# A change to a kernel

A Trainium2 kernel in raw Bass. Each change is traced through the code before it is run; then its result is given, and at the end why.

## The inputs

From the reference program:

~~~python
D_MODEL = 1024
BATCH = 1
SEQ = 512
DEPTH = 2
N_HEADS = 16
HEAD_DIM = D_MODEL // N_HEADS
D_FF = -(-8 * D_MODEL // (3 * 256)) * 256
N_A_LAYERS = DEPTH // 2
N_B_LAYERS = DEPTH - N_A_LAYERS
BLOCK = 128
ROPE_THETA = 10000.0
NORM_EPS = 1e-6
DILATED_BRANCHES = ((128, 1), (512, 4), (2048, 16))
DEPTH_2 = 1
CHUNK = 64
D_SHORT = D_MODEL
D_CONF = D_MODEL
SHORT_K = 3
CONF_K = 31
D_FF_2 = -(-8 * D_MODEL // (3 * 256)) * 256
N_MOD = 6
EPS = 1e-6
LN_EPS = 1e-5
SPLITS = (D_SHORT, 2 * D_SHORT, 3 * D_SHORT,
          3 * D_SHORT + D_CONF, 3 * D_SHORT + 2 * D_CONF,
          3 * D_SHORT + 2 * D_CONF + D_MODEL)
D_IN = 3 * D_SHORT + 2 * D_CONF + 2 * D_MODEL
_drawn_inputs = setup_inputs
def setup_inputs(seed=0):
    out = dict(first_inputs(seed))
    for name, value in second_inputs(seed + 1).items():
        if name != "x":
            out[name + "_2"] = value
    return out
def setup_inputs(seed=0):
    import zlib
    import numpy as np
    out = dict(_drawn_inputs(seed))
    spreads = {}
    factors = {'norm_mix': 3.285,
     'norm_kv': 8.0,
     'norm_ffn': 2.92,
     'norm_final': 2.728,
     'norm_mix_g_2': 3.016,
     'conv_conf_b_2': 27.103,
     'conf_ln_g_2': 51.937,
     'conf_ln_b_2': 183.037,
     'norm_ffn_g_2': 3.701}
    for name, (base, spread) in spreads.items():
        noise = np.random.default_rng([zlib.crc32(name.encode()), seed]).standard_normal(out[name].shape)
        drawn = base * np.exp(spread * noise) if base else spread * noise
        out[name] = __import__('jax').numpy.asarray(drawn.astype(out[name].dtype))
    for name, factor in factors.items():
        out[name] = (out[name] * factor).astype(out[name].dtype)
    return out
~~~

## The kernel

This version passes the check below. Parts that the changes do not touch are left out, as marked.

~~~python
from contextlib import ExitStack
import numpy as np
import concourse.bass as bass
from concourse import mybir
F32 = mybir.dt.float32
F32R = mybir.dt.float32r
BF16 = mybir.dt.bfloat16
ALU = mybir.AluOpType
ACT = mybir.ActivationFunctionType
P = 128
SEQ = 512
D = 1024
KD = D // P
# ... lines 14 to 21 left out
EPS = 1e-6
LN_EPS = 1e-5
BLK = 128
NB = SEQ // BLK
NEG = -1e30
U_QKV = (0, 50)
# ... lines 28 to 35 left out
BANKS = 5
# ... lines 37 to 43 left out
V_MIX0, V_MIX1, V_KV, V_FFN0, V_FFN1, V_FIN, V_MIX2, V_CB, V_LG, V_LB, V_FFN2, V_FIN2, V_C, V_ADA = (
# ... lines 45 to 47 left out
V_ALL = V_CW + KD * CONF_K
# ... lines 49 to 69 left out
def wait(eng, sem, value):
    if isinstance(value, int) and value <= 0:
        return
    eng.wait_ge(sem, value)
# ... lines 74 to 77 left out
def loop(eng, lo, hi, body, peel=False):
# ... lines 79 to 83 left out
def build_program(nc, x_t, const_d, vec_d, stream, ada_w, out_t):
    with ExitStack() as ctx:
        def sb(name, shape, dt=F32, stack=ctx):
            return stack.enter_context(nc.sbuf_tensor(name, shape, dt))
        def sem(name):
            return ctx.enter_context(nc.semaphore(name))
        h = sb("h", [P, KD, SEQ])
        xh, xl = sb("xh", [P, KD, SEQ], F32R), sb("xl", [P, KD, SEQ], F32R)
        yh, yl = sb("yh", [P, KD, SEQ], F32R), sb("yl", [P, KD, SEQ], F32R)
        raw = [sb(f"raw{s}", [P, KD, P]) for s in range(2)]
        wh = [sb(f"wh{s}", [P, KD, P], F32R) for s in range(2)]
        wl = [sb(f"wl{s}", [P, KD, P], F32R) for s in range(2)]
        con = sb("con", [P, C_ALL])
        vec = sb("vec", [P, V_ALL])
        idb, maskb = sb("idb", [P, P], BF16), sb("maskb", [P, P], BF16)
        rstd = sb("rstd", [P, SEQ])
        ssum = sb("ssum", [P, SEQ])
# ... lines 101 to 103 left out
        cs = sb("cs", [P, KD])
# ... lines 105 to 115 left out
        with ExitStack() as r:
            qh, ql, kh, kl = [sb(n, [P, SEQ], F32R, r) for n in ("qh", "ql", "kh", "kl")]
            qkv = [sb(f"qkv{i}", [P, SEQ], F32, r) for i in range(3)]
            vn = sb("vn", [P, NB, P], F32, r)
            ez, sp = [sb(n, [P, BANKS, SEQ], F32, r) for n in ("ez", "sp")]
# ... lines 121 to 129 left out
        csb, sgt = sb("csb", [P, SEQ]), sb("sgt", [P, SEQ])
        cv = sb("cv", [P, PADS + SEQ])
        G = [ctx.enter_context(nc.psum_tensor(f"G{s}", [P, SEQ], F32)) for s in range(2)]
        Z = [ctx.enter_context(nc.psum_tensor(f"Z{s}", [P, SEQ], F32)) for s in range(BANKS)]
        O = ctx.enter_context(nc.psum_tensor("O", [P, SEQ], F32))
        M = Z[BANKS - 1]
        in_vec, in_con = sem("in_vec"), sem("in_con")
        in_h = [sem(f"in_h{n}") for n in range(KD)]
# ... lines 138 to 140 left out
        evac = [sem("evac0"), sem("evac1")]
        consts = sem("consts")
        cs_ready = sem("cs_ready")
        ss_clear = sem("ss_clear")
        sq_ready, sq_added = sem("sq_ready"), sem("sq_added")
# ... lines 146 to 149 left out
        rstd_ready = sem("rstd_ready")
        wide, wide_rstd, wide_ln, wide_out = sem("wide"), sem("wide_rstd"), sem("wide_ln"), sem("wide_out")
# ... lines 152 to 154 left out
        gfe_sum, gfe_ready = sem("gfe_sum"), sem("gfe_ready")
        x_hi, x_lo = sem("x_hi"), sem("x_lo")
# ... lines 157 to 162 left out
        v_tr, v_nat = sem("v_tr"), sem("v_nat")
# ... lines 164 to 184 left out
            return ap.bitcast(F32)
        def tile(buf, n):
            return buf[:, n, :] if isinstance(n, int) else buf[:, bass.ds(n, 1), :].rearrange("p a s -> p (a s)")
        def col(buf, n):
            return buf[:, n:n + 1] if isinstance(n, int) else buf[:, bass.ds(n, 1)]
        ident = con[:, C_ID:C_ID + P]
# ... lines 191 to 200 stand in the diff
                wait(eng, w_lo, 2 * (u - 1) + s + 1)
# ... lines 202 to 212 stand in the diff
                wait(eng, ada_sum, j - 1)
                src = ada_w[j] if isinstance(j, int) else ada_w[bass.ds(j, 1)].rearrange("a p k c -> (a p) k c")
                eng.dma_start(araw[s][:, :, :], src).then_inc(ada_land[s], 16)
            at = 1
            for which in range(2):
                u, j = U_FFN[which], ADA_TILES * which
                with eng.Fori(at, u) as v:
                    load(v, 0)
                    load(v, 1)
                def beside_up(w):
                    for s in range(2):
                        load(2 * w + u + s, 0)
                        load(2 * w + u + s, 1)
# ... lines 226 to 228 left out
                with eng.Fori(0, KD // 2) as w:
                    for s in range(2):
                        load(w + u, s)
# ... lines 232 to 247 left out
        def _(eng):
            def split_hi(u, s):
                if isinstance(u, int) and u >= U_END:
                    return
                wait(eng, landed[s], 16 * (u + 1))
                wait(eng, used, 2 * (u - 1) + s + 1)
                eng.activation(wh[s][:, :, :], raw[s][:, :, :], ACT.Copy).then_inc(w_hi, 1)
            def square(n, s, count, src, ready, value):
                wait_apart(eng, ready, value, passed)
                if not isinstance(count, int) or count > 1:
                    wait_apart(eng, sq_added, count - 1, passed)
                eng.activation(sq[s][:, :], tile(src, n), ACT.Square).then_inc(sq_ready, 1)
# ... lines 260 to 283 left out
            def inverse_root(idx, total, out, eps, between):
                eng.wait_ge(wide, idx + 1)
                eng.activation(between[:, :], total[:, :], ACT.Ln, bias=epsc[:, eps:eps + 1],
                               scale=1.0 / D).then_inc(wide_ln, 1)
                eng.wait_ge(wide_ln, idx + 1)
                eng.activation(out[:, :], between[:, :], ACT.Exp, scale=-0.5).then_inc(wide_rstd, 1)
            def attention(layer):
                base = PAIRS * layer
                def slot(i, par, gemm=True, attn=True):
# ... lines 293 to 301 left out
                    def sticks_a(banks):
                        for c in banks:
                            eng.wait_ge(z_done, BANKS * a + c + 1)
                            eng.activation(stay[:, c, :], Z[c][:, :], ACT.Sigmoid, scale=-1.0).then_inc(stay_ready, 1)
                            eng.activation(ez[:, c, :], Z[c][:, :], ACT.Sigmoid).then_inc(take_ready, 1)
                    def exp_b(hh):
                        eng.wait_ge(zneg, 2 * a + hh + 1)
                        for b in range(NB):
# ... lines 310 to 312 left out
                            eng.activation(ez[:, c, o:o + w], sp[:, c, o:o + w], ACT.Exp, bias=small[:, at + 4:at + 5],
                                           accum_out=small[:, at + 8:at + 9]).then_inc(p_exp, 1)
                    def copy_turned(c, turn):
                        eng.wait_ge(p_tr, BANKS * (gp - 1) + turn)
                        eng.activation(sp[:, c, :], Z[c][:, :], ACT.Copy).then_inc(p_cp_a, 1)
                    def copy_hi(dst, j):
                        if layer == 0:
# ... lines 320 to 323 left out
                        eng.activation(dst[:, :], qkv[j][:, :], ACT.Copy).then_inc(qk_hi, 1)
                    def values():
                        eng.wait_ge(v_tr, gp)
                        eng.activation(vn[:, :, :].rearrange("p b d -> p (b d)"), O[:, :], ACT.Copy).then_inc(v_nat, 1)
                    def out_hi():
                        wait_apart(eng, pv_done, gp, passed)
                        eng.activation(tile(yh, a), O[:, :], ACT.Copy).then_inc(o_hi, 1)
                    if layer == 0:
                        if attn:
                            sticks_a((0, 1, 2))
                            values()
                            sticks_a((3, 4))
# ... lines 336 to 341 stand in the diff
                            copy_turned(2, 3)
                            copy_turned(4, 5)
                        split(1)
                        if gemm:
                            copy_hi(kh, 1)
                        if attn:
                            out_hi()
                        split(2)
                    else:
                        if attn:
# ... lines 352 to 354 left out
                        if attn:
# ... lines 356 to 362 left out
                        if attn:
# ... lines 364 to 373 left out
            def ffn(which, hid, last):
                u, f = U_FFN[which], FT * which
                for part, nt in enumerate(PARTS):
                    with eng.Fori(u, u + nt) as v:
                        n = v - u
                        split_hi(v + 1, 0)
                        if which < 2:
                            eng.wait_ge(evac[0], v + 1)
                            eng.activation(si[:, :], gs[:, :], ACT.Silu).then_inc(silu, 1)
# ... lines 383 to 385 left out
                        else:
                            eng.wait_ge(used, 2 * v + 1)
                            eng.wait_ge(evac[1], v)
                            eng.activation(sgt[:, :], G[0][:, :], ACT.Silu).then_inc(evac[0], 1)
                            split_hi(v + 1, 1)
                            wait_apart(eng, evac[1], v + 1, passed)
                            eng.activation(tile(hid, n), csb[:, :], ACT.Copy).then_inc(a_hi, 1)
                    u, f = u + nt, f + nt
                    if part < len(PARTS) - 1:
                        with eng.Fori(u, u + KD // 2) as v:
                            split_hi(v + 1, 0)
                            split_hi(v + 1, 1)
# ... lines 398 to 400 left out
            def modulated(rnd, shift, hi):
                r = KD // 2 * rnd
                for i in range(KD // 2):
                    n = 2 * i
                    eng.wait_ge(mod_t, 2 * (r + i) + 1)
                    eng.activation(hi[:, n, :], Z[n % 4][:, :], ACT.Identity,
                                   bias=modc[:, shift + n:shift + n + 1]).then_inc(mod_hi0, 1)
                    eng.wait_ge(mod_t, 2 * (r + i) + 2)
                    wait(eng, mod_lo[1], r + i)
                    eng.activation(tmp[1][:, :], Z[1][:, :], ACT.Identity,
# ... lines 411 to 426 stand in the diff
            eng.preload_act_table_set("natural_log_exp_and_others")
            attention(1)
            residual(U_WO[1], Q_FFN1, V_FFN1)
            def last_of_first(u):
                eng.preload_act_table_set("natural_log_exp_and_others")
                eng.wait_ge(gfe_ready, 1)
                residual(u, Q_FIN, fin=True)
            ffn(1, yh, last_of_first)
            inverse_root(W_MIX2, O, O, 1, rstd)
            inverse_root(W_FIN, WF, WF, 0, csb)
            modulated(0, M_SH1, xh)
            with eng.Fori(U_CONF, U_CONF + KD) as u:
                split_hi(u + 1, 0)
                eng.wait_ge(used, 2 * u + 1)
                eng.wait_ge(evac[1], u)
                eng.activation(sgt[:, :], G[0][:, :], ACT.Sigmoid).then_inc(evac[0], 1)
                split_hi(u + 1, 1)
            with eng.Fori(0, KD // 2) as i:
                for par in range(2):
# ... lines 446 to 453 left out
                    eng.activation(csb[:, :], G[s][:, :], ACT.Copy).then_inc(evac[s], 1)
# ... lines 455 to 459 left out
            with eng.Fori(U_GA, U_GA + KD) as u:
# ... lines 461 to 463 left out
                eng.activation(sgt[:, :], G[0][:, :], ACT.Sigmoid).then_inc(evac[0], 1)
# ... lines 465 to 467 left out
            def gate_b(n):
                u, s = U_GB + n // 2, n % 2
                eng.wait_ge(used, 2 * u + s + 1)
                eng.activation(sgb[:, n, :], G[s][:, :], ACT.Sigmoid).then_inc(evac[s], 1)
# ... lines 472 to 508 left out
        def _(eng):
            def split_lo(u, s):
                if isinstance(u, int) and u >= U_END:
                    return
                eng.wait_ge(w_hi, 2 * u + s + 1)
                eng.tensor_tensor(wl[s][:, :, :], raw[s][:, :, :], f32(wh[s][:, :, :]), ALU.subtract).then_inc(w_lo, 1)
# ... lines 515 to 518 left out
            def residual(u0, gate=None, x_before=None, x2_before=None, gains=None, gains2=None, last=False):
                def pair(u):
                    for s in range(2):
# ... lines 522 to 525 left out
                        else:
                            eng.scalar_tensor_tensor(tile(h, n), G[s][:, :], col(modc, gate + n), tile(h, n),
                                                     ALU.mult, ALU.add).then_inc(evac[s], 1)
# ... lines 529 to 538 left out
            def statistic(idx, eps, between=None):
                r = idx - (idx > S_MEAN)
                eng.wait_ge(stat, idx + 1)
                eng.tensor_scalar(var4[:, :], O[:, 0:NB], 1.0 / D, eps, ALU.mult, ALU.add).then_inc(var_ready, 1)
                eng.wait_ge(root_ready, r + 1)
                eng.tensor_tensor(tmp[0][:, :].rearrange("p (b t) -> p b t", b=NB),
                                  ident.unsqueeze(1).to_broadcast([P, NB, P]),
                                  root4[:, :].unsqueeze(2).to_broadcast([P, NB, P]), ALU.mult).then_inc(diag_ready, 1)
                if between is not None:
                    split_lo(*between)
                eng.wait_ge(spread, r + 1)
                eng.tensor_copy(rstd[:, :], O[:, :]).then_inc(rstd_ready, 1)
            def attention(layer):
                base = PAIRS * layer
                def slot(i, par, gemm=True, attn=True):
                    p = 2 * i + par
                    a, gp = p - 1, p + base
                    def step(j):
                        g = 3 * par + j
                        return U_QKV[layer] + 3 * i + g // 2, g % 2
                    def split_step(j):
                        u, s = step(j)
                        split_lo(u + 1, s)
                    def project(j, split=True):
                        u, s = step(j)
                        eng.wait_ge(used, 2 * u + s + 1)
                        if j < 2:
                            wait(eng, qk_lo, 2 * gp)
                        else:
                            wait(eng, v_tr, gp)
                        if layer == 1 and j < 2:
                            scale = (HD ** -0.5, 1.0)[j]
                            for dst, at in ((qkv[j], C_COS), (tmp[j], C_SIN)):
                                mm = eng.scalar_tensor_tensor(dst[:, :], G[s][:, :], scale, con[:, at:at + SEQ], ALU.mult,
                                                              ALU.mult)
                            mm.then_inc(evac[s], 1)
                        elif j == 0:
# ... lines 576 to 582 stand in the diff
                        eng.wait_ge(stay_ready, BANKS * a + c + 1)
                        for o, w in ((0, 384), (384, 128)) if c < 2 else ((0, 256), (256, 256)) if c == 2 else ((0, SEQ),):
                            part = stay[:, c, o:o + w][:, ::-1]
                            eng.tensor_tensor_scan(part, part, ones[:, 0:1].to_broadcast([P, w]), 1.0, ALU.mult,
                                                   ALU.mult).then_inc(left, 1)
                    def take_a(c):
                        eng.wait_ge(take_ready, BANKS * a + c + 1)
                        eng.wait_ge(left, 2 * NB * a + (2, 4, 6, 7, 8)[c])
                        eng.tensor_tensor(ez[:, c, 0:SEQ - 1], ez[:, c, 0:SEQ - 1], stay[:, c, 1:SEQ],
                                          ALU.mult).then_inc(taken, 1)
                    def maxima_b(hh):
                        n = 2 * a + hh
                        for b in range(NB):
                            c, o = query_strip(hh, b)
                            w, at = BLK * (b + 1), C_COUNT + OFF_Q[b]
                            wait_apart(eng, z_done, BANKS * (gp - 1) + c + 1, passed)
                            eng.tensor_tensor_reduce(sp[:, c, o:o + w], Z[c][:, o:o + w], con[:, at:at + w], 1.0, -3e38,
                                                     ALU.add, ALU.max, small[:, 16 * hh + b:16 * hh + b + 1])\
                               .then_inc(zmax, 1)
                        eng.wait_ge(zmax, NB * n + NB)
                        eng.tensor_scalar(small[:, 16 * hh + 4:16 * hh + 8], small[:, 16 * hh:16 * hh + 4], -1.0, None,
                                          ALU.mult).then_inc(zneg, 1)
                    def normalise_b(hh):
# ... lines 606 to 610 left out
                        for b in range(NB):
                            c, o = query_strip(hh, b)
                            w, at = BLK * (b + 1), 16 * hh + 12 + b
                            eng.tensor_scalar(ez[:, c, o:o + w], ez[:, c, o:o + w], small[:, at:at + 1], None,
                                              ALU.mult).then_inc(p_norm, 1)
                    def copy_turned(c, turn):
                        eng.wait_ge(p_tr, BANKS * (gp - 1) + turn)
                        eng.tensor_copy(sp[:, c, :], Z[c][:, :]).then_inc(p_cp_d, 1)
                    def out_lo():
                        eng.wait_ge(o_hi, gp)
                        eng.tensor_tensor(tile(yl, a), O[:, :], f32(tile(yh, a)), ALU.subtract).then_inc(o_lo, 1)
                    if layer == 0:
                        if attn:
                            leave_a(0)
                            leave_a(1)
                            take_a(0)
                            leave_a(2)
                            take_a(1)
                            leave_a(3)
                            take_a(2)
# ... lines 631 to 638 stand in the diff
                        if gemm:
                            project(1)
                        if attn:
                            out_lo()
                        if gemm:
                            project(2)
                    else:
                        if attn:
                            maxima_b(0)
                            maxima_b(1)
                        if gemm:
                            project(0, False)
                        if attn:
                            normalise_b(0)
                        if gemm:
                            split_step(0)
                        if attn:
# ... lines 656 to 658 left out
                        if gemm:
                            project(1)
# ... lines 661 to 670 left out
            def ffn(which, last):
                u, f = U_FFN[which], FT * which
                for part, nt in enumerate(PARTS):
                    def hidden(v):
                        n = v - u
                        if which < 2:
                            eng.wait_ge(used, 2 * v + 1)
                            wait(eng, silu, n + f)
                            eng.tensor_tensor(gs[:, :], G[0][:, :], rstd[:, :], ALU.mult).then_inc(evac[0], 1)
# ... lines 680 to 682 left out
                            wait(eng, a_raw, n + f)
                            eng.tensor_tensor(us[:, :], G[1][:, :], rstd[:, :], ALU.mult).then_inc(evac[1], 1)
                            split_lo(v + 1, 1)
                        else:
# ... lines 687 to 690 left out
                            eng.tensor_tensor(csb[:, :], G[1][:, :], sgt[:, :], ALU.mult).then_inc(evac[1], 1)
# ... lines 692 to 699 left out
            def modulated(rnd, gm, shift, hi, lo):
                r = KD // 2 * rnd
                def scaled(bank, n):
                    eng.scalar_tensor_tensor(bank[:, :], h[:, n, :], gmc[:, gm + n:gm + n + 1], O[:, :], ALU.mult,
                                             ALU.mult).then_inc(mod_t, 1)
                def even_lo(i):
                    n = 2 * i
                    eng.wait_ge(mod_hi0, r + i + 1)
                    eng.scalar_tensor_tensor(lo[:, n, :], Z[n % 4][:, :], modc[:, shift + n:shift + n + 1],
                                             f32(hi[:, n, :]), ALU.add, ALU.subtract).then_inc(mod_lo[0], 1)
                for i in range(KD // 2):
                    wait(eng, mod_lo[0], r + i - 1)
                    scaled(Z[2 * i % 4], 2 * i)
                    if i > 0:
                        even_lo(i - 1)
                    wait(eng, mod_x1, r + i)
                    scaled(Z[1], 2 * i + 1)
                even_lo(KD // 2 - 1)
            chain = Z
            def taps(t, part, parts):
                for k in range(-(-CONF_K * part // parts), -(-CONF_K * (part + 1) // parts)):
                    total = chain[k % 2][:, :]
                    weight = col(vec, CONF_K * t + V_CW + k)
                    window = tile(cin[:, :, k:k + SEQ], t)
                    if k < 2:
                        wait(eng, tap_d, NV_OPS * t)
                        eng.tensor_scalar(total, window, weight, None, ALU.mult).then_inc(tap_d, 1)
                    else:
                        eng.wait_ge(tap_d, NV_OPS * t + k - 1)
                        eng.scalar_tensor_tensor(tile(acc, t) if k == CONF_K - 2 else total, window, weight, total,
                                                 ALU.mult, ALU.add).then_inc(tap_d, 1)
            def conv_end(t):
                eng.wait_ge(tap_d, NV_OPS * t + CONF_K)
                eng.scalar_tensor_tensor(tile(acc, t), chain[0][:, :], col(vec, V_CB + t), tile(acc, t), ALU.add,
# ... lines 734 to 752 stand in the diff
            eng.wait_ge(ada_mm, half)
            eng.tensor_tensor(modc[:, 0:half], M[:, 0:half], vec[:, V_ADA:V_ADA + half], ALU.add).then_inc(modc_ready, 1)
# ... lines 755 to 768 stand in the diff
                                  ALU.add).then_inc(modc_ready, 1)
                eng.wait_ge(modc_ready, 2)
                for at, scale, gain in ((0, M_SC1, V_MIX2), (KD, M_SC2, V_FFN2)):
                    eng.scalar_tensor_tensor(gmc[:, at:at + KD], modc[:, scale:scale + KD], 1.0, vec[:, gain:gain + KD],
                                             ALU.add, ALU.mult).then_inc(gmc_ready, 1)
                eng.wait_ge(gmc_ready, 1)
                eng.tensor_tensor(gmc[:, 0:KD], gmc[:, 0:KD], vec[:, V_FIN:V_FIN + KD], ALU.mult).then_inc(gmc_ready, 1)
                residual(u)
            ffn(1, last_of_first)
            def output(n):
                eng.scalar_tensor_tensor(tile(h, n), tile(h, n), col(vec, V_FIN + n), WF[:, :],
                                         ALU.mult, ALU.mult).then_inc(y_ready, 1)
            eng.wait_ge(gmc_ready, 3)
            eng.wait_ge(wide_rstd, W_MIX2 + 1)
            modulated(0, 0, M_SH1, xh, xl)
            eng.wait_ge(wide_rstd, W_FIN + 1)
            eng.wait_ge(padded, 2)
            def conf(t):
                for m in range(4):
# ... lines 788 to 791 left out
                    eng.tensor_tensor(tile(cin[:, :, PADC:], n), G[1][:, :], sgt[:, :], ALU.mult).then_inc(evac[1], 1)
# ... lines 793 to 799 left out
            def short(i):
                t = i + 2
                for par in range(2):
# ... lines 803 to 812 left out
                    wait(eng, s_lo, n)
                    eng.tensor_tensor(cv[:, PADS:], G[s][:, :], csb[:, :], ALU.mult).then_inc(evac[s], 1)
                    uv, sv = u, s
                    taps(t, 3 * par + 1, 6)
                    for k in range(SHORT_K):
                        weight = col(vec, SHORT_K * n + V_SW + k)
                        if k == 0:
                            eng.wait_ge(evac[sv], uv + 1)
                            eng.tensor_scalar(Z[2][:, :], cv[:, 0:SEQ], weight, None, ALU.mult).then_inc(s_tap, 1)
                        else:
                            eng.wait_ge(s_tap, SHORT_K * n + k)
                            eng.scalar_tensor_tensor((Z[2] if k == 1 else sq[1])[:, :], cv[:, k:k + SEQ], weight,
                                                     Z[2][:, :], ALU.mult, ALU.add).then_inc(s_tap, 1)
# ... lines 826 to 828 left out
                    eng.tensor_tensor(sq[0][:, :], G[s][:, :], sq[1][:, :], ALU.mult).then_inc(evac[s], 1)
# ... lines 830 to 835 left out
            with eng.Fori(0, 2) as i:
                for m in range(4):
# ... lines 838 to 844 left out
                    eng.tensor_tensor(tile(ma, n), G[1][:, :], sgt[:, :], ALU.mult).then_inc(evac[1], 1)
# ... lines 846 to 848 left out
                        conv_end(t)
            eng.wait_ge(stat, S_MEAN + 1)
            eng.tensor_scalar(tmp[0][:, :], O[:, :], 1.0 / D, None, ALU.mult).then_inc(var_ready, 1)
            eng.wait_ge(var_ready, S_MEAN + 1)
            for n in range(KD):
                eng.tensor_tensor(acc[:, n, :], acc[:, n, :], tmp[0][:, :], ALU.subtract).then_inc(centred, 1)
# ... lines 855 to 861 stand in the diff
                eng.tensor_tensor(yl[:, n, :], acc[:, n, :], f32(yh[:, n, :]), ALU.subtract).then_inc(u_lo, 1)
            ahead = 2
            for n in range(KD + ahead):
                if n < KD:
                    eng.tensor_tensor(acc[:, n, :], acc[:, n, :], rstd[:, :], ALU.mult).then_inc(ln_t, 1)
                if n == 1:
                    split_lo(U_GB + 2, 1)
                if n >= ahead:
                    ln_lo(n - ahead)
                if n - ahead == 2:
                    split_lo(U_GB + 3, 0)
                if n - ahead == 3:
                    split_lo(U_GB + 3, 1)
                if n - ahead == 6:
                    split_lo(U_CO, 0)
            split_lo(U_CO, 1)
            eng.wait_ge(evac[1], U_GB)
            def mix(u):
                for s in range(2):
                    n = 2 * (u - U_CO) + s
                    wait(eng, mix_lo, n - 1)
                    eng.wait_ge(used, 2 * u + s + 1)
                    eng.tensor_tensor(tmp[s][:, :], G[s][:, :], tile(sgb, n), ALU.mult).then_inc(evac[s], 1)
                    split_lo(u + 1, s)
                    eng.wait_ge(evac[s], u + 1)
                    eng.tensor_tensor(tmp[s][:, :], tmp[s][:, :], tile(ma, n), ALU.add).then_inc(mix_t, 1)
                    eng.wait_ge(mix_hi, n + 1)
                    eng.tensor_tensor(tile(xl, n), tmp[s][:, :], f32(tile(xh, n)), ALU.subtract).then_inc(mix_lo, 1)
# ... lines 890 to 892 left out
            eng.wait_ge(wide_rstd, W_FFN2 + 1)
            modulated(1, KD, M_SH2, yh, yl)
            ffn(2, lambda u: residual(u, gate=M_G2, last=True))
            eng.wait_ge(wide_rstd, W_OUT + 1)
            for n in range(POOL_OUT, KD):
                eng.scalar_tensor_tensor(h[:, n, :], h[:, n, :], vec[:, V_FIN2 + n:V_FIN2 + n + 1], O[:, :],
                                         ALU.mult, ALU.mult).then_inc(done_d, 1)
        @block.gpsimd
        def _(eng):
            def clear(count):
                eng.memset(ssum[:, :], 0.0).then_inc(ss_clear, 1)
                eng.wait_ge(ss_clear, count + 1)
            def add_square(s, count):
                eng.wait_ge(sq_ready, count + 1)
                wait(eng, sq_added, count)
                eng.tensor_tensor(ssum[:, :], ssum[:, :], sq[s][:, :], ALU.add).then_inc(sq_added, 1)
# ... lines 909 to 932 left out
            def inverse_root(idx, cleared):
                eng.wait_ge(var_ready, idx + 1)
                eng.tensor_tensor(root4[:, :], var4[:, :], mhalf[:, 0:1].to_broadcast([P, NB]), ALU.pow)\
                   .then_inc(root_ready, 1)
                clear(cleared)
# ... lines 938 to 970 left out
            def fold_ada(j, s):
                eng.wait_ge(ada_land[s], 8 * (j + 2 - s))
                wait(eng, ada_sum, j)
                eng.tensor_tensor(aprod[:, :, :], araw[s][:, :, :], cs[:, :].unsqueeze(2).to_broadcast([P, KD, P]),
                                  ALU.mult).then_inc(ada_fold, 1)
                for m, half in enumerate((4, 2)):
                    eng.wait_ge(ada_fold, 3 * j + m + 1)
                    eng.tensor_tensor(aprod[:, 0:half, :], aprod[:, 0:half, :], aprod[:, half:2 * half, :],
                                      ALU.add).then_inc(ada_fold, 1)
                eng.wait_ge(ada_fold, 3 * j + 3)
                wait(eng, ada_mm, j - 1)
                eng.tensor_tensor(asum[s][:, :], aprod[:, 0, :], aprod[:, 1, :], ALU.add).then_inc(ada_sum, 1)
            def ffn(which, hid_h, hid_l, rnd):
                f = FT * which
                def hidden(m, part):
                    n = m - f
                    if which < 2:
# ... lines 988 to 990 left out
                        wait(eng, a_lo, m)
                        eng.tensor_tensor(af[:, :], si[:, :], us[:, :], ALU.mult).then_inc(a_raw, 1)
# ... lines 993 to 1014 left out
                add_round(rnd, second=which == 1, but_last=which > 0)
            def split_lo(u, s):
                eng.wait_ge(w_hi, 2 * u + s + 1)
                eng.wait_ge(w_lo, 2 * u + s)
                eng.tensor_tensor(wl[s][:, :, :], raw[s][:, :, :], f32(wh[s][:, :, :]), ALU.subtract).then_inc(w_lo, 1)
            eng.memset(mhalf[:, :], -0.5).then_inc(ss_clear, 1)
# ... lines 1021 to 1040 stand in the diff
            clear_after(W_FIN, Q_FIN)
            eng.memset(cin[:, :, 0:PADC], 0.0).then_inc(padded, 1)
            eng.memset(cv[:, 0:PADS], 0.0).then_inc(padded, 1)
            modulated(0, xh, xl)
            with eng.Fori(U_CONF + 1, U_GB + 1) as u:
# ... lines 1046 to 1054 stand in the diff
            ffn(2, xh, xl, Q_OUT)
            for n in range(POOL_OUT):
                eng.wait_ge(hg_ready, n + 1)
                eng.wait_ge(wide_out, 1)
# ... lines 1059 to 1076 stand in the diff
                with eng.Fori(u0, u0 + pairs) as u:
                    for s in range(2):
                        product(u, s, src_h, src_l, ready, before, kt)
            def both(u, src_h, src_l, ready, before):
                for k in range(KD):
                    for s in range(2):
                        product(u, s, src_h, src_l, ready, before, ks=[k])
            def statistic(ready, count, total=ssum, at=0):
                eng.wait_ge(ready, count)
                for b in range(NB):
                    mm = eng.matmul(O[:, at + b:at + b + 1], total[:, BLK * b:BLK * b + BLK], ones[:, 0:1], start=True, stop=True)
                mm.then_inc(stat, 1)
            def wide_sum(out, first, count, total, last, ready, value, start=True, finish=True):
                if start:
                    eng.wait_ge(first, count)
                    eng.matmul(out[:, :], ones, total, start=True, stop=False)
                if finish:
                    eng.wait_ge(ready, value)
                    eng.matmul(out[:, :], ones, last[:, :], start=False, stop=True).then_inc(wide, 1)
            def spread_root(idx):
                eng.wait_ge(diag_ready, idx - (idx > S_MEAN) + 1)
                eng.matmul(O[:, :], ones, tmp[0][:, :], start=True, stop=True).then_inc(spread, 1)
            def attention(layer):
                base = PAIRS * layer
                x_before = 2 * KD * layer
                def slot(i, par, gemm=True, attn=True):
# ... lines 1103 to 1107 left out
                    def project(lo, hi):
                        if not gemm:
                            for m in range(lo * 14 // 24, hi * 14 // 24):
                                product(U_WO[layer], m // 7, yh, yl, o_lo, base, ks=[m % 7])
                            return
                        for j in range(3):
                            ks = range(max(lo - 8 * j, 0), min(hi - 8 * j, 8))
                            u, s = step(j)
                            if len(ks) == 0:
                                continue
                            if layer == 1 and j > 0:
                                product(u, s, x2h, x2l, x2_lo, 0, ks=ks)
                            else:
                                product(u, s, xh, xl, x_lo, x_before, ks=ks)
# ... lines 1122 to 1126 left out
                    def scores():
# ... lines 1128 to 1131 left out
                        for turn in TURNS:
                            for x, y in ((0, 0), (0, 1), (1, 0)):
                                for hh, b in enumerate(turn):
# ... lines 1135 to 1141 left out
                                    mm = eng.matmul(Z[c][:, o:o + w], st[x][rows, blk], mv[y][rows, cols], start=first,
# ... lines 1143 to 1145 left out
                                    elif x == 1 and b == 2:
                                        mm.then_inc(half_bank, 1)
                    def turn_weights(hh):
                        if layer == 0:
                            eng.wait_ge(taken, BANKS * a + 4 + hh)
# ... lines 1151 to 1153 left out
                        for b in ((1, 3, 0, 2), (2, 1, 3, 0))[hh]:
                            c, o = key_strip(hh, b)
                            for q in range(b, NB):
                                cq, oq = query_strip(hh, q)
                                at = oq + BLK * b
                                mm = eng.transpose(Z[c][:, o + BLK * (q - b):o + BLK * (q - b) + BLK],
                                                   ez[:, cq, at:at + BLK], ident)
                            if b == 3 or b == 0 or (b, hh) == (2, 1):
                                mm.then_inc(p_tr, 1)
                    def weighted():
                        eng.wait_ge(v_nat, gp)
                        for b in (3, 2, 1, 0):
# ... lines 1166 to 1171 left out
                            for hh in range(2):
                                rows = slice(HD * hh, HD * hh + HD)
                                c, o = key_strip(hh, b)
                                mm = eng.matmul(O[rows, BLK * b:SEQ], vn[:, b, rows], sp[:, c, o:o + w],
                                                start=b == 3, stop=b == 0, skip_group_check=True)
                        mm.then_inc(pv_done, 1)
                    def values():
                        u, s = step(-1)
                        eng.wait_ge(evac[s], u + 1)
                        for b in range(NB):
                            mm = eng.transpose(O[:, BLK * b:BLK * b + BLK], qkv[2][:, BLK * b:BLK * b + BLK], ident)
                        mm.then_inc(v_tr, 1)
                    if layer == 0 and attn:
                        scores()
                        project(0, 2)
                        values()
                        project(2, 10)
                        turn_weights(0)
                        project(10, 13)
                        turn_weights(1)
                        project(13, 15)
# ... lines 1193 to 1204 stand in the diff
                        values()
                        project(4, 12)
                        turn_weights(0)
                        project(12, 15)
                        turn_weights(1)
                        project(15, 17)
                        weighted()
                        project(17, 24)
                    else:
                        project(0, 8)
                        statistic(sq_added, KD * (Q_MID + 1))
                        project(8, 10)
                        spread_root(S_MID)
                        project(10, 17)
                        eng.wait_ge(modc_ready, 1)
                        project(17, 24)
                slot(0, 0, attn=False)
# ... lines 1222 to 1226 left out
            def modulation(j, s):
                eng.wait_ge(ada_sum, j + 1)
                eng.matmul(col(M, j), asum[s][:, :], ones[:, 0:1], start=True, stop=True).then_inc(ada_mm, 1)
# ... lines 1230 to 1355 left out
~~~

## The check

Each version is built for the chip and then run in the instruction-level simulator with its race detector on. The run must end, and the outputs must be finite and agree with the reference within bounds. A version can fail by a data race, a semaphore race, a deadlock, NaN or inf, wrong values, a read of memory that it has not written, or a refusal by the build. The simulator fills memory that was never written with NaN and refuses most reads of bytes that still belong to an earlier tile.

## Change 1, to the kernel above

~~~diff
--- before.py
+++ after.py
@@ -191,10 +191,12 @@
         ones = con[:, C_ONE:C_ONE + P]
         ssum2 = con[:, C_COUNT:C_COUNT + SEQ]
         Q_IN, Q_FFN0, Q_MID, Q_FFN1, Q_FIN, Q_VAR, Q_FFN2, Q_OUT = range(8)
-        S_IN, S_FFN0, S_MID, S_FFN1, S_MEAN, S_VAR = range(6)
-        W_MIX2, W_FIN, W_FFN2, W_OUT = range(4)
+        S_FFN0, S_MID, S_FFN1, S_MEAN, S_VAR = range(5)
+        W_IN, W_MIX2, W_FIN, W_FFN2, W_OUT = range(5)
         POOL_OUT = 3
         WF = Z[3]
+        FIRST_V = Z[3]
+        first_sq = [sp[:, c, :] for c in range(BANKS)] + [ez[:, c, :] for c in range(KD - BANKS)]
         @block.sync
         def _(eng):
             def load(u, s):
@@ -202,11 +204,11 @@
                 g = 2 * u + s
                 src = stream[g] if isinstance(g, int) else stream[bass.ds(g, 1)].rearrange("a p k c -> (a p) k c")
                 eng.dma_start(raw[s][:, :, :], src).then_inc(landed[s], 16)
+            load(0, 0)
             eng.dma_start(vec[:, :], vec_d).then_inc(in_vec, 16)
-            load(0, 0)
             for n in range(KD):
                 eng.dma_start(h[:, n, :], x_t[:, n, :]).then_inc(in_h[n], 16)
-                if n == 1:
+                if n == 3:
                     load(0, 1)
             eng.dma_start(con[:, :], const_d).then_inc(in_con, 16)
             def load_ada(j, s):
@@ -336,6 +338,11 @@
                         split(0)
                         if attn:
                             copy_turned(1, 1)
+                        else:
+                            eng.wait_ge(gfe_sum, 2)
+                            inverse_root(W_IN, O, rstd, 0, csb)
+                            eng.preload_act_table_set("sigmoid_and_others")
+                            eng.activation(cs[:, :], vec[:, V_C:V_C + KD], ACT.Silu).then_inc(cs_ready, 1)
                         if gemm:
                             copy_hi(qh, 0)
                         if attn:
@@ -411,16 +418,17 @@
                                    bias=modc[:, shift + n + 1:shift + n + 2]).then_inc(mod_x1, 1)
                     eng.wait_ge(mod_x1, r + i + 1)
                     eng.activation(hi[:, n + 1, :], tmp[1][:, :], ACT.Copy).then_inc(mod_hi1, 1)
+            eng.preload_act_table_set("natural_log_exp_and_others")
+            split_hi(0, 0)
             eng.wait_ge(in_vec, 16)
-            eng.activation(cs[:, :], vec[:, V_C:V_C + KD], ACT.Silu).then_inc(cs_ready, 1)
             for n in range(KD):
-                if n < 2:
-                    split_hi(0, n)
+                if n == 4:
+                    split_hi(0, 1)
                 eng.wait_ge(in_h[n], 16)
                 eng.activation(xh[:, n, :], h[:, n, :], ACT.Copy,
                                scale=vec[:, V_MIX0 + n:V_MIX0 + n + 1]).then_inc(x_hi, 1)
-                square(n, n % 2, n, h, in_h[n], 16)
-            eng.preload_act_table_set("sigmoid_and_others")
+            for n in range(KD):
+                eng.activation(first_sq[n], h[:, n, :], ACT.Square).then_inc(sq_ready, 1)
             attention(0)
             residual(U_WO[0], Q_FFN0, V_FFN0)
             ffn(0, yh, lambda u: residual(u, Q_MID, V_MIX1, V_KV))
@@ -576,7 +584,8 @@
                             eng.scalar_tensor_tensor(qkv[j][:, :], G[s][:, :], HD ** -0.5, rstd[:, :], ALU.mult,
                                                      ALU.mult).then_inc(evac[s], 1)
                         else:
-                            eng.tensor_tensor(qkv[j][:, :], G[s][:, :], rstd[:, :], ALU.mult).then_inc(evac[s], 1)
+                            bank = G[s] if attn or j < 2 else FIRST_V
+                            eng.tensor_tensor(qkv[j][:, :], bank[:, :], rstd[:, :], ALU.mult).then_inc(evac[s], 1)
                         if split:
                             split_step(j)
                     def leave_a(c):
@@ -631,8 +640,11 @@
                             take_a(3)
                             leave_a(4)
                             take_a(4)
+                        if not attn:
+                            split_step(0)
+                            eng.wait_ge(wide_rstd, W_IN + 1)
                         if gemm:
-                            project(0)
+                            project(0, attn)
                         if attn:
                             copy_turned(3, 2)
                             copy_turned(0, 4)
@@ -734,19 +746,24 @@
                                          ALU.add).then_inc(tap_d, 1)
                 eng.wait_ge(tap_d, NV_OPS * t + CONF_K + 1)
                 eng.tensor_tensor(ssum[:, :], ssum[:, :], tile(acc, t), ALU.add).then_inc(tap_d, 1)
+            split_lo(0, 0)
             for n in range(KD):
-                if n < 2:
-                    split_lo(0, n)
+                if n == 6:
+                    split_lo(0, 1)
                 operand_lo(xh, xl, n, vec[:, V_MIX0 + n:V_MIX0 + n + 1], x_hi, x_lo, n)
+            for n in range(1, KD):
+                eng.wait_ge(sq_ready, n + 1)
+                if n > 1:
+                    eng.wait_ge(sq_added, n - 1)
+                eng.tensor_tensor(ssum[:, :], first_sq[0] if n == 1 else ssum[:, :], first_sq[n],
+                                  ALU.add).then_inc(sq_added, 2 if n == KD - 1 else 1)
             eng.wait_ge(in_con, 16)
             for dst, c in ((idb, C_ID), (maskb, C_MASK)):
                 eng.tensor_copy(dst[:, :], con[:, c:c + P]).then_inc(consts, 1)
-            statistic(S_IN, EPS)
-            eng.wait_ge(rstd_ready, 1)
             attention(0)
             residual(U_WO[0], x_before=KD, gains=V_FFN0)
             statistic(S_FFN0, EPS, between=(U_FFN[0] + 1, 0))
-            eng.wait_ge(rstd_ready, 2)
+            eng.wait_ge(rstd_ready, 1)
             ffn(0, lambda u: residual(u, x_before=2 * KD, gains=V_MIX1, x2_before=0, gains2=V_KV))
             half = ADA_TILES
             eng.tensor_tensor(gfe[:, :], vec[:, V_FIN:V_FIN + KD], vec[:, V_FIN:V_FIN + KD], ALU.mult).then_inc(gfe_sum, 1)
@@ -755,14 +772,14 @@
             eng.wait_ge(gfe_sum, 4)
             eng.tensor_scalar(gfe[:, :], gfe[:, :], EPS, None, ALU.add).then_inc(gfe_sum, 1)
             statistic(S_MID, EPS)
-            eng.wait_ge(rstd_ready, 3)
+            eng.wait_ge(rstd_ready, 2)
             for at in (C_COS, C_SIN):
                 eng.tensor_tensor(con[:, at:at + SEQ], con[:, at:at + SEQ], rstd[:, :], ALU.mult).then_inc(tables, 1)
             eng.wait_ge(tables, 2)
             attention(1)
             residual(U_WO[1], x_before=3 * KD, gains=V_FFN1)
             statistic(S_FFN1, EPS, between=(U_FFN[1] + 1, 0))
-            eng.wait_ge(rstd_ready, 4)
+            eng.wait_ge(rstd_ready, 3)
             def last_of_first(u):
                 eng.wait_ge(ada_mm, 2 * half)
                 eng.tensor_tensor(modc[:, half:2 * half], M[:, half:2 * half], vec[:, V_ADA + half:V_ADA + 2 * half],
@@ -855,7 +872,7 @@
                 if n in (3, 7):
                     split_lo(U_GB + 1, n // 4)
             statistic(S_VAR, LN_EPS, between=(U_GB + 2, 0))
-            eng.wait_ge(rstd_ready, 5)
+            eng.wait_ge(rstd_ready, 4)
             eng.wait_ge(centred, KD)
             def ln_lo(n):
                 eng.wait_ge(u_hi, n + 1)
@@ -1021,20 +1038,18 @@
             eng.memset(phalf[:, :], 0.5).then_inc(gfe_sum, 1)
             eng.memset(epsc[:, 0:1], EPS).then_inc(gfe_sum, 1)
             eng.memset(epsc[:, 1:2], EPS * EPS).then_inc(gfe_sum, 1)
+            eng.wait_ge(wide, W_IN + 1)
             clear(1)
-            for n in range(KD):
-                add_square(n % 2, n)
-            inverse_root(S_IN, 2)
             attention(0)
             add_round(Q_FFN0)
-            inverse_root(S_FFN0, 3)
+            inverse_root(S_FFN0, 2)
             eng.wait_ge(cs_ready, 1)
             ffn(0, yh, yl, Q_MID)
-            inverse_root(S_MID, 4)
+            inverse_root(S_MID, 3)
             attention(1)
             add_round(Q_FFN1)
             eng.memset(ssum2, 0.0).then_inc(sq2_added, 2)
-            inverse_root(S_FFN1, 5)
+            inverse_root(S_FFN1, 4)
             eng.wait_ge(gfe_sum, 5)
             eng.tensor_tensor(gfe[:, :], gfe[:, :], phalf[:, 0:1].to_broadcast([P, KD]), ALU.pow).then_inc(gfe_ready, 1)
             ffn(1, yh, yl, Q_FIN)
@@ -1046,9 +1061,9 @@
                 for s in range(2):
                     split_lo(u, s)
             eng.wait_ge(var_ready, S_MEAN + 1)
-            clear(6)
+            clear(5)
             add_round(Q_VAR)
-            inverse_root(S_VAR, 7)
+            inverse_root(S_VAR, 6)
             add_round(Q_FFN2, but_last=True)
             clear_after(W_FFN2, Q_FFN2)
             modulated(1, yh, yl)
@@ -1059,18 +1074,20 @@
                 eng.tensor_tensor(h[:, n, :], acc[:, n, :], tmp[0][:, :], ALU.mult).then_inc(done_p, 1)
         @block.tensor
         def _(eng):
-            def product(u, s, src_h, src_l, ready, before, kt=KD, ks=None):
+            def product(u, s, src_h, src_l, ready, before, kt=KD, ks=None, bank=None):
+                total = G[s] if bank is None else bank
                 for k in (range(kt) if ks is None else ks):
                     if k == 0:
                         eng.wait_ge(w_lo, 2 * u + s + 1)
-                        wait(eng, evac[s], u)
+                        if bank is None:
+                            wait(eng, evac[s], u)
                     if ready is mod_lo:
                         eng.wait_ge(ready[k % 2], before // 2 + k // 2 + 1)
                     else:
                         eng.wait_ge(ready, before + k + 1)
-                    eng.matmul(G[s][:, :], wh[s][:, k, :], src_h[:, k, :], start=k == 0, stop=False)
-                    eng.matmul(G[s][:, :], wh[s][:, k, :], src_l[:, k, :], start=False, stop=False)
-                    mm = eng.matmul(G[s][:, :], wl[s][:, k, :], src_h[:, k, :], start=False, stop=k == kt - 1)
+                    eng.matmul(total[:, :], wh[s][:, k, :], src_h[:, k, :], start=k == 0, stop=False)
+                    eng.matmul(total[:, :], wh[s][:, k, :], src_l[:, k, :], start=False, stop=False)
+                    mm = eng.matmul(total[:, :], wl[s][:, k, :], src_h[:, k, :], start=False, stop=k == kt - 1)
                     if k == kt - 1:
                         mm.then_inc(used, 1)
             def steps(u0, pairs, src_h, src_l, ready, before, kt=KD):
@@ -1193,12 +1210,14 @@
                         weighted()
                         project(15, 24)
                     elif layer == 0:
-                        both(U_QKV[0], xh, xl, x_lo, 0)
+                        project(0, 13)
                         eng.wait_ge(in_con, 16)
+                        eng.wait_ge(sq_added, KD)
+                        eng.matmul(O[:, :], ones, ssum[:, :], start=True, stop=True).then_inc(wide, 1)
+                        project(13, 16)
+                        product(1, 0, xh, xl, x_lo, 0, bank=FIRST_V)
                         eng.wait_ge(consts, 2)
-                        statistic(sq_added, KD)
-                        spread_root(S_IN)
-                        project(16, 24)
+                        eng.wait_ge(evac[0], 2)
                     elif attn:
                         project(0, 4)
                         scores()
~~~

### Trace

1. Hunks in diff order.
 - Names: `S_IN` goes, the S indices drop by one, `W_IN`=0 shifts the W indices, `FIRST_V = Z[3]`, `first_sq` lies in `sp[0..4]` and `ez[0..2]`.
 - Sync: `load(0, 0)` first, `load(0, 1)` after h tile 3.
 - Scalar slot, layer 0 without attn: `inverse_root(W_IN, O, rstd, 0, csb)`, then Silu into `cs`.
 - Scalar start: splits move; squares go to `first_sq`.
 - Vector `project`: the `else` arm picks `G[s]` or `FIRST_V`.
 - Vector slot: `split_step(0)`, then a wait on `wide_rstd`.
 - Vector start: adds squares into `ssum`; `statistic(S_IN)` goes; the `rstd_ready` waits drop by one.
 - Pool: waits on `wide`; the first eight adds and one root go; clear counts change.
 - Tensor: `product` gains `bank`; layer 0's first slot is rewritten.

2. Start-up order. Could `split_lo(0, 1)` at n=6 hang? It needs `w_hi` 2, from Scalar's `split_hi(0, 1)` at n=4, which needs `landed[1]` 16 from the load after h tile 3. Vector at n=0..5 needs only `x_hi` progress, and Scalar does not need Vector there. `split_lo(0, 0)` needs `w_hi` 1, from the first split. No cycle.

3. Square sum. n=1 waits `sq_ready` 2 and adds `first_sq[0]` and `first_sq[1]`; `sq_added`=1. n=2 waits `sq_added` 1. n=7 waits 6 and increments by 2, giving 8 = KD. `ssum` is written by n=1 before any read, so its lost initial clear is harmless. The next round's Pool addition expects count 8, which holds.

4. Is `ssum` cleared too early? Pool waits `wide` ≥ 1 before `clear(1)`. That increment sits on the matmul reading `ssum`. `mhalf` gives `ss_clear` 1 and the clear gives 2, matching `clear(1)`. Later counts 2, 3, 4, 5, 6 follow with one clear removed. The body of `clear_after` is left out; in the old code it already did not consume one of these counts.

5. Root on Scalar. `gfe_sum` ≥ 2 covers `phalf` and `epsc[:, 0:1]`, the bias column that is read. Pool's fourth memset comes after them on each core. Ln waits `wide` 1, Exp waits `wide_ln` 1, and Vector waits `wide_rstd` 1 before reading `rstd`. `csb` is allocated after the nested stack closes, so it may alias its buffers. The first squares were fully read before `wide`, and `qkv` is written only after `wide_rstd`, so no live value is hit whichever placement holds.

6. First slot of layer 0. Tensor: `project(0, 13)` finishes q and k-tiles 0..4 of k; the wide sum goes into O; `project(13, 16)` finishes k. `used` is 2. `product(1, 0, bank=FIRST_V)` needs `w_lo` 3. Vector supplies it with `split_step(0)` before waiting on `wide_rstd`, and Scalar's `split(0)` precedes its wait on `wide`. No loop closes. Vector evacuates q (`evac[0]`=1), k (`evac[1]`=1), then v on `used` 3 from Z[3], giving `evac[0]`=2.

7. Could scores overwrite Z[3] before that v is read? Tensor ends the slot with `eng.wait_ge(evac[0], 2)`, on the read's own completion. That closes layer 0. O is next written by `values()`, which waits `evac[0]` 2, after the Scalar read through `wide_rstd`.

8. Indices. Statistics now run from `S_FFN0`=0, and one Tensor `statistic` and one `spread_root` went with it; `stat`, `root_ready`, `spread` and `rstd_ready` lose one each. `S_MEAN`=3 keeps the `idx > S_MEAN` correction. The wide counters gain one, and the printed users name W constants. Any raw numbers in left-out lines are unseen.

9. The `bank` choice in Vector's `project` is shared by both layers. The arms are `if layer == 1 and j < 2`, `elif j == 0`, `else`. So layer 1's v (j=2) also runs `bank = G[s] if attn or j < 2 else FIRST_V`. Does layer 1 have a slot with gemm and without attn? Tensor calls `slot(0, 0, attn=False)` from `attention(layer)`, and its last arm, holding `statistic(sq_added, KD * (Q_MID + 1))` and `spread_root(S_MID)`, is exactly that slot for layer 1. Vector's layer-1 arm carries the matching `if attn` guards. Its call of project(2) is in left-out lines, but qkv[2] has to be filled for `values()`, and the printed code fills it only in this method.

10. Which bank does Tensor fill there? Its `project` calls `product(u, s, x2h, x2l, x2_lo, 0, ks=ks)` with no `bank`, so `total = G[s]`. Step 2 has g=2, s=0: v lands in G[0]. Vector waits for `used` and then computes `qkv[2] = Z[3] * rstd`. Z[3] was last used by layer 0's scores and turned weights in every printed writer; `modulation` uses M = Z[4]. Those bytes are written and finite, so no NaN is expected.

11. Size of the effect. The v of pair 0 in layer 1, all 512 positions and two of sixteen heads, becomes stale attention data times `rstd`. `values()` transposes it into O and `weighted()` multiplies it in. It enters the residual through WO, and everything after depends on it. This happens on every schedule and is no rounding difference.

12. Is the same read also unordered? Tensor's layer-1 slot lacks the `evac[0]` wait added for layer 0. The next slot does `project(0, 4)`, whose step (u=U+1, s=1) waits on `evac[1]`, then `scores()`, which writes Z[3] before `values()` waits on `evac[0]`. No printed line orders Vector's read before that write. The opening waits of `scores` (lines 1128 to 1131) are left out, so a data race is possible but not established.

13. Legality. A Vector instruction with Z[3] and SBUF `rstd` has one PSUM tensor input, and the wide matmul fills 512 fp32 columns of one bank. Both are allowed.

14. Weighing. Layer 0's rearrangement closes, its riskiest access being Z[3] guarded by `evac[0]` ≥ 2. Layer 1's first v is read from a bank that Tensor did not fill, certain on every schedule. The race on that read is second, resting on unseen waits. The forecast is finite, wrong outputs, with a reported race as the alternative.

Verdict before the run: it gives wrong values (chance of passing: 4 in 100).

### Result

The version failed with a data race.

~~~text
PsumBankConflict: PSUM bank conflict (core 0): PE WRITE(Z3) and the earlier DVE READ(Z3) both use PSUM bank 5, partitions 0-31, and nothing orders them: the earlier instruction is DVE instruction #389 and engine PE is only synchronized with DVE instructions through #388.
Prior Instruction I-3260 : DVE TensorTensor wait:S[v_tr]>=8 out=[dt.float32@qkv2_set:[[512, 128], [1, 512]]] in=[dt.float32@Z3_set:[[512, 128], [1, 512]], dt.float32@rstd_set:[[512, 128], [1, 512]]] op=AluOpType.mult  update:S[evac0]++1
Current Instruction I-8999 :  PE Matmult out=[dt.float32@Z3_set:[[512, 128], [1, 512]]] in=[dt.float32r@kh_set:[[512, 64], [1, 512]], dt.float32r@qh_set+384:[[512, 64], [1, 128]]] start_tensor_calc=True stop_tensor_calc=False tile_size=(64, 128) tile_position=(0, 0) 
~~~

## Trying a fix

Step 9 found this fault, and step 12 its unordered side. The DVE TensorTensor that waits for `v_tr` 8 and writes `qkv2` is layer 1's first v, reading Z3 through `FIRST_V`; the PE matmul of `kh` and `qh` into Z3 is a score. The bank choice must also test `layer == 0`.

~~~diff
--- before.py
+++ after.py
@@ -585,5 +585,5 @@
                                                      ALU.mult).then_inc(evac[s], 1)
                         else:
-                            bank = G[s] if attn or j < 2 else FIRST_V
+                            bank = G[s] if attn or j < 2 or layer == 1 else FIRST_V
                             eng.tensor_tensor(qkv[j][:, :], bank[:, :], rstd[:, :], ALU.mult).then_inc(evac[s], 1)
                         if split:
~~~

Layer 1's first v is again read from G[0], the bank that Tensor's `product` fills, and its `evac[0]` increment orders the next write there, as before the change. Layer 0 keeps `FIRST_V` and its wait for `evac[0]` 2. No count moves. The remaining risk is a second fault behind this one, in a raw index or a semaphore count of the left-out lines; the run passed layer 0 without a report, which lowers that risk. Chance of passing: 85 in 100.

The patched version passed the check.

The pass confirms that the patched line removes both the unordered pair and the wrong source: layer 1's first v comes from G[0] again, while layer 0 keeps `FIRST_V`. It cures the fault, adds no wait and gives up no part of the change. The run tested the hunks together, so none is proven alone, and the patched version was not run on a chip. The printed lines show no other place to mend.

## Why change 1 failed

The deciding rule is in the message, and the Trainium skill's PSUM page agrees: two engines that share a bank and quadrant must be ordered. Before the change this v was read from `G[s]`, whose next writer waits on `evac[0]` in `product`. On a chip the wrong v does harm on any timing, by the code; a collision is possible as well (not run).

The trace in hindsight. Steps 9 and 10 reached the real line, and step 12 named the very pair, but it stopped at "possible but not established", and step 14 put wrong values first. Step 14 ranked by certainty, because the race rested on waits that are left out. It did not weigh when each fault is met: a wrong value shows only when outputs are compared, while an unordered pair is reported when the second access runs.

Printed code pointed to the race. `values()` waits `eng.wait_ge(evac[s], u + 1)`, here `evac[0]` >= 52, after `scores()`; the change itself adds `eng.wait_ge(evac[0], 2)` in layer 0 before any score can write Z3. Both would be superfluous if `scores()` already waited for the v evacuation. Layer 1's first slot got no such line, and step 12's wait on `evac[1]` covers k only. Step 7 had found that the added wait protects Z3, without carrying the point over to layer 1.

The second fault, the stale v of steps 10 and 11, is absent from the patched version. Its pass brought up no fault in the other counts.

To carry over. When one step of a shared helper is moved to another PSUM bank, list every layer and slot that reaches the new choice, and check there both that the producer uses that bank and that the bank's next writer waits for this read. Rank an unordered bank pair ahead of wrong outputs, since the checker meets it during the run.
